# A change to a kernel

A Trainium2 kernel in raw Bass. Each change is traced through the code before it is run; then its result is given, and at the end why.

## The inputs

From the reference program:

~~~python
D_MODEL = 1024
BATCH = 1
SEQ = 512
DEPTH = 1
DEC_BATCH = 8
DEC_SEQ = 16
PAST_LEN = 512
CHUNK = 64
D_CONV = 1024
CONV_W = 3
N_RET_HEADS = 4
RET_DK = 256
RET_DV = 512
D_RET_QK = N_RET_HEADS * RET_DK
D_RET_V = N_RET_HEADS * RET_DV
D_FF = 2816
ROPE_BASE = 10000.0
LN_EPS = 1e-5
GN_EPS = 1e-6
ALPHA = (2 * DEPTH) ** 0.25
BETA = (8 * DEPTH) ** -0.25
SPLITS = (D_CONV, D_CONV, D_CONV, D_RET_QK, D_RET_QK, D_RET_V, D_RET_V, D_MODEL, D_MODEL)
D_IN = sum(SPLITS)
kernel_name = "hybrid_shortconv_retention_macaron_deepnorm_step"
_drawn_inputs = setup_inputs
def setup_inputs(seed: int = 0) -> dict:
    key = jax.random.key(seed)
    ks = jax.random.split(key, 24)
    f32 = jnp.float32
    def nrm(k, shape, scale):
        return jax.random.normal(k, shape, f32) * scale
    def gain(k):
        return 1.0 + nrm(k, (DEPTH, D_MODEL), 0.02)
    def bias(k):
        return nrm(k, (DEPTH, D_MODEL), 0.02)
    col_scale = jnp.concatenate([
        jnp.full((n,), BETA if i in (2, 5) else 1.0, f32) for i, n in enumerate(SPLITS)])
    return {
        "x_prompt": nrm(ks[0], (BATCH, SEQ, D_MODEL), 1.0),
        "x_sample": nrm(ks[1], (DEC_BATCH, DEC_SEQ, D_MODEL), 1.0),
        "cache_conv": nrm(ks[2], (DEPTH, DEC_BATCH, CONV_W - 1, D_CONV), 1.0),
        "state_ret": nrm(ks[3], (DEPTH, DEC_BATCH, N_RET_HEADS, RET_DK, RET_DV), 1.0),
        "ln1_g": gain(ks[4]),
        "ln1_b": bias(ks[5]),
        "ffn1_w_up": nrm(ks[6], (DEPTH, D_MODEL, 2 * D_FF), D_MODEL ** -0.5),
        "ffn1_w_down": nrm(ks[7], (DEPTH, D_FF, D_MODEL), BETA * D_FF ** -0.5),
        "w_in": nrm(ks[8], (DEPTH, D_MODEL, D_IN), D_MODEL ** -0.5) * col_scale,
        "conv_w": nrm(ks[9], (DEPTH, CONV_W, D_CONV), CONV_W ** -0.5),
        "w_conv_br": nrm(ks[10], (DEPTH, D_CONV, D_MODEL), BETA * D_CONV ** -0.5),
        "w_ret_br": nrm(ks[11], (DEPTH, D_RET_V, D_MODEL), BETA * D_RET_V ** -0.5),
        "w_out": nrm(ks[12], (DEPTH, D_MODEL, D_MODEL), BETA * D_MODEL ** -0.5),
        "ln2_g": gain(ks[13]),
        "ln2_b": bias(ks[14]),
        "ffn2_w_up": nrm(ks[15], (DEPTH, D_MODEL, 2 * D_FF), D_MODEL ** -0.5),
        "ffn2_w_down": nrm(ks[16], (DEPTH, D_FF, D_MODEL), BETA * D_FF ** -0.5),
        "ln3_g": gain(ks[17]),
        "ln3_b": bias(ks[18]),
    }
def setup_inputs(seed=0):
    import zlib
    import numpy as np
    out = dict(_drawn_inputs(seed))
    spreads = {}
    factors = {'ln2_g': 2.717, 'ln2_b': 2.836, 'ln3_g': 2.875, 'ln3_b': 2.903}
    for name, (base, spread) in spreads.items():
        noise = np.random.default_rng([zlib.crc32(name.encode()), seed]).standard_normal(out[name].shape)
        drawn = base * np.exp(spread * noise) if base else spread * noise
        out[name] = __import__('jax').numpy.asarray(drawn.astype(out[name].dtype))
    for name, factor in factors.items():
        out[name] = (out[name] * factor).astype(out[name].dtype)
    return out
~~~

## The kernel

This version passes the check below. Parts that the changes do not touch are left out, as marked.

~~~python
from contextlib import ExitStack
import concourse.bass as bass
import numpy as np
from concourse import mybir
D = 1024
NP, NS_, TS = 512, 8, 16
NT = NP + NS_ * TS
TT = NT // 128
PT = NP // 128
HALF = NT // 2
KT = D // 128
D_FF = 2816
FT = D_FF // 128
PAIRS = 10
GROUPS = (2, 4, 4, 4, 4, 4)
H, DK, DV = 4, 256, 512
PAST_LEN = 512
ALPHA = 2.0 ** 0.25
# ... lines 19 to 26 stand in the diff
FFN_CHUNKS = 4 + FT
QUADS = 2 * PAIRS
NQRAW = 2
HEAD_CHUNKS = 12
# ... lines 31 to 59 left out
class Count:
    def __init__(self, at=0):
        self.at = at
    def __call__(self, more=0):
        return self.at + more
    def past(self, n):
        return self.at >= n
    def add(self, k=1):
        self.at += k
A11, S12, A12, S3, A22, S4 = range(6)
SLOT = {A11: 0, S12: 1, A12: 3, S3: 4, A22: 5, S4: 6}
def operand_order(stage):
    order = [(0, what) for what in range(6)]
    quads, group = QUAD_COUNT[stage], QUAD_GROUP[stage]
    for q in range(quads):
        starts, ends = q % group == 0, q % group == group - 1
        if starts and q + 1 < quads:
            order.append((q + 1, A11))
        if q + 1 < quads:
            order += [(q + 1, S12), (q + 1, A12), (q + 1, S3)]
            if not ends and q + 2 < quads:
                order.append((q + 2, A11))
# ... lines 82 to 84 left out
PLACE = [{item: n for n, item in enumerate(operand_order(stage))} for stage in range(3)]
P1, P6, P7, P4 = range(4)
def chain_order(stage):
    order = []
    quads, group = QUAD_COUNT[stage], QUAD_GROUP[stage]
    for q in range(quads):
        if q % group == 0:
            order.append((q, P1))
        order += [(q, P6), (q, P7)]
        if q % group != group - 1:
            order.append((q + 1, P1))
        order.append((q, P4))
    assert len(order) == len(set(order)) == 4 * quads
    return order
LINK = [{item: n for n, item in enumerate(chain_order(stage))} for stage in range(3)]
# ... lines 100 to 104 left out
    return local(n) + more >= QUAD_COUNT[stage_of(n)]
def chained(n, product):
    stage = stage_of(n)
    return 4 * QUAD_START[stage] + LINK[stage][local(n), product] + 1
# ... lines 109 to 114 stand in the diff
    f32, f32r = mybir.dt.float32, mybir.dt.float32r
    ALU, ACT = mybir.AluOpType, mybir.ActivationFunctionType
    ctx = ExitStack()
    with ctx:
        def sb(name, shape, dt=f32):
            return ctx.enter_context(nc.sbuf_tensor(name, shape, dt))
        def sem(name):
            return ctx.enter_context(nc.semaphore(name))
        z = sb("z", [128, TT, D])
        xh_at = (nc.sbuf_base + 31) // 32 * 32
        xh = sb("xh", [128, KT, NT], f32r)
        xl_at = (nc.sbuf_base + 31) // 32 * 32
        xl = sb("xl", [128, KT, NT], f32r)
# ... lines 128 to 133 left out
        mv = sb("mv", [128, TT + 1, 2])
# ... lines 135 to 167 left out
        xin = Region(h_at).take("xin", [128, KT, NT])
# ... lines 169 to 215 left out
        ps = ctx.enter_context(nc.psum_tensor("ps", [128, 8, 512], f32))
# ... lines 217 to 229 left out
        psum_full, psum_free = sem("psum_full"), sem("psum_free")
# ... lines 231 to 239 left out
        gate_r_in, mix_in = ([sem(f"{name}{i}") for i in range(KT // 2)] for name in ("gate_r_in", "mix_in"))
        merged_sum, merged_hi, merged_ready = sem("merged_sum"), sem("merged_hi"), sem("merged_ready")
        dve_step = sem("dve_step")
        act_done = sem("act_done")
# ... lines 244 to 250 stand in the diff
        packed = sem("packed")
        keys_masked = sem("keys_masked")
        conv_ready = sem("conv_ready")
        state_in = [sem(f"state_in{i}") for i in range(4)]
# ... lines 255 to 258 left out
        def cols(k, w, of):
            return of[:, k * w:(k + 1) * w]
# ... lines 261 to 274 left out
        def pair(b):
            return ps[:, b:b + 2, 0:HALF]
# ... lines 277 to 280 left out
        def gated_parts(n):
            dp, pt = (n // 2, n % 2) if n < 4 else (n - 4, None)
            dvs = slice(2 * dp, 2 * dp + 2)
            if n < 4:
                def part(t):
                    return t[:, dvs, 256 * pt:256 * pt + 256].rearrange("p k (t r) -> p t k r", t=2)
                tmp = ogt[:, 512 * pt:512 * pt + 512].rearrange("p (t k r) -> p t k r", t=2, k=2)
                return part(ogh), part(ogl), tmp, part(sg)
# ... lines 289 to 296 left out
        def _(sync):
            ck, qk = Count(), Count()
# ... lines 299 to 305 left out
            def load_quad(stage):
# ... lines 307 to 309 left out
                for part, what in ((0, S3), (1, A22)):
# ... lines 311 to 313 left out
                    sync.dma_start(qraw[:, slot, :], a["quads"][2 * n + part]).then_inc(quad_loaded[slot], 16)
                qk.add()
            def load_x(n):
                half, ks = X_PIECES[n]
                c, f = slice(half * HALF, (half + 1) * HALF), slice(ks[0], ks[-1] + 1)
                sync.dma_start(xin[:, f, c], a["x_T"][:, f, c]).then_inc(x_in[n], 16)
# ... lines 320 to 389 left out
            assert (ck.at, qk.at) == (CHUNKS, sum(QUAD_COUNT))
        @block.gpsimd
        def _(pool):
            ck, hk, qk = Count(FIRST_HI), Count(FIRST_HI), Count()
            def high(n):
                while hk.at < min(n, CHUNKS):
                    c = hk.at
                    if c >= NSPL:
                        pool.wait_ge(chunk_used, c - NSPL + 1)
                    pool.dma_start(wh[:, c % NSPL, :], a["weights"][c]).then_inc(hi_loaded[c % NSPL], 16)
                    hk.add()
            def low():
                c = ck.at
                high(c + 1)
                r = c % NSPL
                pool.wait_ge(raw_loaded[r], 16 * (c // NSPL + 1))
                pool.wait_ge(hi_loaded[r], 16 * (c // NSPL + 1 - len(range(r, FIRST_HI, NSPL))))
                pool.tensor_tensor(wl[:, r, :], raw[:, r, :], wh[:, r, :].bitcast(f32),
                                   ALU.subtract).then_inc(chunk_split, 1)
                ck.add()
            def sums(stage):
                n = qk.at
                if n == QUAD_START[stage] + QUAD_COUNT[stage]:
# ... lines 413 to 421 left out
                    pool.wait_ge(quad_ready, operand(n - 1, S3))
                pool.tensor_tensor(qs[:, 2, :], qraw[:, c0, 0:512], qraw[:, c0, 512:1024],
                                   ALU.add).then_inc(pool_sums, 1)
                qk.add()
# ... lines 426 to 431 stand in the diff
                sums(2 * k)
                if k == 1:
                    high(ck(2))
                    low()
                high(ck(2))
                low()
                low()
                sums(2 * k)
                for g in range(1, len(GROUPS)):
                    high(ck(3))
                    for _ in range(3):
                        sums(2 * k)
                        low()
                    sums(2 * k)
# ... lines 446 to 454 stand in the diff
                    low()
                for _ in range(len(PROJECTIONS) - 5):
                    sums(1)
            ffn(0)
            projections()
            for _ in range(KT - 1 + H * HEAD_CHUNKS + KT - 1):
                high(ck(2))
                low()
            low()
            ffn(1)
        @block.tensor
        def _(pe):
            ck, bk, hr, zr, hd, kc = (Count() for _ in range(6))
# ... lines 468 to 484 left out
            def chunk():
                s = ck.at % NSPL
                ck.add()
                if ck() > FIRST_HI:
                    pe.wait_ge(chunk_split, ck(-FIRST_HI))
                elif ck() > 1:
                    pe.wait_ge(first_low, ck(1))
                return s
            def idle_products(n, b):
                for _ in range(n):
                    mm(ps[:, b, 0:HALF], ones[:, 0:128], ones[:, :], True, True)
            def unit(w_of, x_hi, x_lo, kts, x_wait=None, skipped=0):
                b = bank(2)
                for half in range(2):
                    c = slice(half * HALF, (half + 1) * HALF)
                    for k in range(kts):
                        if x_wait:
                            x_wait(half, k)
# ... lines 503 to 513 stand in the diff
                        if half == 1:
                            last.then_inc(psum_full, 2)
                            owed[0] = chunk_each
            def unit_of_chunk(x_hi=xh, x_lo=xl, x_wait=None):
                s = chunk()
                unit(lambda k: (cols(k, 128, wh[:, s, :]), cols(k, 128, wl[:, s, :])), x_hi, x_lo, KT, x_wait)
                owed[0] = True
            def natural(n_chunks, l_hi, l_lo, before=None, ends_stage=False, led=None):
                b0 = bk.at - LEAD if led is not None else bk.at
                def product(s, k, t):
# ... lines 524 to 526 left out
                    last = mm3(ps[:, (b0 + t) % 8, :], (l_hi[:, k, tok], l_lo[:, k, tok]),
                               (cols(kk, 512, wh[:, s, :]), cols(kk, 512, wl[:, s, :])),
                               k == 0, k == 2 * n_chunks - 1)
                    if k == 2 * n_chunks - 1:
                        last.then_inc(psum_full, 1)
                for c in range(n_chunks - 3 * ends_stage):
                    leads = led is not None and c == 0
                    s = led if leads else chunk()
# ... lines 535 to 540 left out
                if ends_stage:
                    slots = []
                    for tiles in (range(EARLY), range(EARLY, TT)):
                        for n in range(3):
                            c = n_chunks - 3 + n
                            if tiles[0] == 0:
                                slots.append(chunk())
                                before(2 * c + 1)
                            for t in tiles:
                                for kk in range(2):
                                    product(slots[n], 2 * c + kk, t)
                            owed[0] = tiles[0] > 0
            def last_down(led, h0):
                b0 = bk.at - LEAD
                def product(s, half, k, t):
                    at = (t + 3 * half) if t < EARLY else 2 * EARLY + 2 * half + (t - EARLY)
# ... lines 557 to 559 left out
                    last = mm3(ps[:, (b0 + at) % 8, :], (hh[:, k, tok], hl[:, k, tok]),
                               (cols(kk, 512, wh[:, s, :]), cols(kk, 512, wl[:, s, :])), k == 0, k == 3)
                    if k == 3:
                        last.then_inc(psum_full, 1)
# ... lines 564 to 578 left out
            def first_down():
                slots, b0 = [], bk.at
                def product(n, t, k):
                    tok = slice(t * 128, (t + 1) * 128)
                    last = mm3(ps[:, (b0 + n * TT + t) % 8, :], (hh[:, k, tok], hl[:, k, tok]),
                               (cols(k, 512, wh[:, slots[n], :]), cols(k, 512, wl[:, slots[n], :])), k == 0, k == 1)
                    if k == 1:
                        last.then_inc(psum_full, 1)
# ... lines 587 to 611 left out
            def product(bank_at, slot, x, start):
                for k in range(4):
                    last = mm3(ps[:, bank_at, 0:HALF], (cols(k, 128, wqh[:, slot, :]), cols(k, 128, wql[:, slot, :])),
                               (x[0][:, k, :], x[1][:, k, :]), start and k == 0, k == 3, adds=not start)
                return last
            first_half, second_half = slice(0, HALF), slice(HALF, NT)
            b11 = xh[:, 0:4, first_half], xl[:, 0:4, first_half]
            b21 = xh[:, 4:8, first_half], xl[:, 4:8, first_half]
            b22 = xh[:, 4:8, second_half], xl[:, 4:8, second_half]
# ... lines 621 to 627 left out
            def quad(n):
# ... lines 629 to 645 left out
                elif stage_of(n) != 1:
# ... lines 647 to 659 left out
                    pe.wait_ge(first_low, k // 4 + 1)
            def ffn(first):
                if not first:
                    first_units()
# ... lines 664 to 672 stand in the diff
                    led = None
                    if g:
                        for q in range(4):
                            led = quad(n)
# ... lines 677 to 680 left out
                    elif g < len(GROUPS) - 1:
                        for half in range(2):
                            natural(tiles // 2, hh, hl, lambda k: pe.wait_ge(h_ready, h0 + k + 1),
                                    led=None if half else led)
                    else:
# ... lines 686 to 691 stand in the diff
                        b = bank()
                        if q == 0 and t == EARLY - 1:
                            idle_products(IDLE_TILE, b)
# ... lines 695 to 725 stand in the diff
                    last = nc.tensor.transpose(cols(k, 128, ps[:, b, :]), src, ident[:, :])
                    if owed[0]:
                        owed[0] = False
                        last.then_inc(chunk_used, 1)
                last.then_inc(psum_full, 1)
# ... lines 731 to 733 left out
            def state_products(group, slots):
                for bb in slots:
                    kc.add()
                    pe.wait_ge(keys_masked, kc())
                    for d in range(2):
                        b = bank()
                        last = mm(ps[:, b, :], km[:, bb, d * 128:(d + 1) * 128],
                                  vp[:, (4 * group + bb) // 2, :], True, True)
                    last.then_inc(psum_full, 2)
            def cross(group, i):
# ... lines 744 to 746 left out
                for d in range(2):
                    for bb in range(4):
                        s = 16 * (4 * group + bb)
                        mm(ps[32 * bb:32 * bb + 32, b, :], qx[:, d, s:s + 32], cols(d, DV, state[:, bb, :]),
                           d == 0, False)
                for bb in range(4):
                    s = SC0[4] + 16 * (4 * group + bb)
                    last = mm(ps[32 * bb:32 * bb + 32, b, :], sc[:, s:s + 32], vs[:, :], False, True)
                last.then_inc(psum_full, 1)
            def head(i):
                u0 = bk.at
                natural(4, xh, xl)
# ... lines 759 to 761 left out
                for j in range(TT):
# ... lines 763 to 766 left out
                    for d in range(2):
                        last = mm3(ps[:, b, at:at + n], (kh[:, d, kt], kl[:, d, kt]),
                                   (qh[:, d, q0:q0 + n], ql[:, d, q0:q0 + n]), d == 0, d == 1)
                    if j != 3:
                        last.then_inc(psum_full, 1)
                for _ in range(2):
# ... lines 773 to 776 left out
                for t in range(PT):
                    b = bank()
                    for j in range(t + 1):
                        c = SC0[j] + (t - j) * 128
                        last = mm3(ps[:, b, :], (sch[:, c:c + 128], scl[:, c:c + 128]),
                                   (vh[:, j, :], vl[:, j, :]), j == 0, j == t)
                    last.then_inc(psum_full, 1)
# ... lines 784 to 791 left out
                for dp in range(2):
                    for t in range(0, PT, 2):
                        transposed([cols(2 * dp + k, 128, on[:, 1 + t + n, :]) for n in range(2) for k in range(2)])
                for dp in range(2):
                    transposed([cols(2 * dp + k, 128, o) for k in range(2) for o in (on[:, 0, :], on5[:, :])])
                for d in range(2):
                    b = bank()
                    c = slice(d * 128, (d + 1) * 128)
                    for j in range(PT):
                        last = mm3(ps[:, b, :], (knh[:, j, c], knl[:, j, c]), (vh[:, j, :], vl[:, j, :]),
                                   j == 0, j == PT - 1)
                    last.then_inc(psum_full, 1)
                assert bk.at - u0 == U_OUT
                for m in range(4):
                    s = chunk()
                    w_ofs = [lambda k, u=u: (cols(2 * k + u, 128, wh[:, s, :]), cols(2 * k + u, 128, wl[:, s, :]))
                             for u in range(2)]
                    if m == 0:
                        bank(4)
                        by_halves(bk.at - 4, w_ofs, (ogh, ogl), 4, lambda half: head_wait())
                    else:
                        for w_of in w_ofs:
                            unit(w_of, ogh, ogl, 4, skipped=SKIPPED if m == 3 and w_of is w_ofs[1] else 0)
                    owed[0] = True
                    if m == 0:
                        state_products(1, (2, 3))
                bk.add(SKIPPED)
# ... lines 819 to 825 stand in the diff
                    quad(PROJ + q)
                for _ in range(2):
                    unit_of_chunk()
                unit_of_chunk(zh, zl, lambda half, k: pe.wait_ge(conv_ready, k + 1))
                for _ in range(KT - 1):
# ... lines 831 to 838 left out
            for half in range(2):
                natural(4, xh, xl, lambda k: pe.wait_ge(merged_ready, k + 1), ends_stage=half == 1)
            begin_stage()
            ffn(False)
# ... lines 843 to 849 stand in the diff
                ins.then_inc(act_done, 1)
            def copy(out, in_, **kw):
                return nc.scalar.activation(out, in_, ACT.Copy, **kw)
            def full(n=1):
                b = bk.at % 8
                bk.add(n)
                act.wait_ge(psum_full, bk())
                return b
# ... lines 858 to 860 left out
            def quad_hi_part(n, what):
# ... lines 862 to 868 left out
                hi.add()
                assert hi.at == operand(n, what)
                copy(quad_slot(wqh, what), quad_source(n, what)).then_inc(quad_hi, 1)
            def chain_copy(n, product, out, **kw):
                act.wait_ge(chain_full, chained(n, product))
                copy(out, ps[:, roles[n][0], 0:HALF], **kw).then_inc(chain_copied, 1)
            def first_copy(n):
                chain_copy(n, P1, pu[:, n % 2, 0, :])
            def plain_hi(n):
                act.wait_ge(plain_summed, n + 1)
                result(copy(hh[:, n % 2, :], h32[:, :]))
            def x_hi_parts(stage):
                for j, t in enumerate((0, 2, 1, 3)):
                    act.wait_ge(t_summed, 4 * stage + j + 1)
                    copy(th[:, t, :], t32[:, t, :]).then_inc(t_hi, 1)
            def window(ffn):
# ... lines 885 to 888 left out
                b = full(2)
# ... lines 890 to 901 left out
            def gate(n):
# ... lines 903 to 914 left out
                else:
                    at = 2 * (m // 2 % 2)
                    act.wait_ge(h_summed, m // 2 + 1)
                    copy(by_tile(hh[:, at:at + 2, :]), c).then_inc(h_hi, 1)
            def quad(n):
# ... lines 920 to 932 left out
                chain_copy(n, P7, pu[:, n % 2, 2, :], scale=-1.0)
# ... lines 934 to 941 left out
                chain_copy(n, P4, c[:, 2, :], scale=-1.0)
                if prepares:
                    quad_hi_part(n + 1, A22)
                full(banks_of(n))
# ... lines 946 to 956 left out
            def roots(c0, c1):
                root.add()
                act.wait_ge(root_asked, root())
                result(nc.scalar.activation(rt[:, 1, c0:c1], rt[:, 0, c0:c1], ACT.Sqrt))
            def roots_and_to_T():
                for tiles in (range(EARLY), range(EARLY, TT)):
# ... lines 963 to 975 stand in the diff
                act.dma_start(xin[:, f, c], a["x_T"][:, f, c]).then_inc(x_in[n], 16)
            def first_hi_part(c, part=slice(0, D)):
                act.wait_ge(raw_loaded[c % NSPL], 16 * (c // NSPL + 1))
                copy(wh[:, c % NSPL, part], raw[:, c % NSPL, part]).then_inc(first_hi, 1)
            for n, (half, ks) in enumerate(X_PIECES):
                c, f = slice(half * HALF, (half + 1) * HALF), slice(ks[0], ks[-1] + 1)
                act.wait_ge(x_in[n], 16)
                result(copy(xh[:, f, c], xin[:, f, c]))
# ... lines 984 to 997 left out
            act.wait_ge(z_ready, TT)
# ... lines 999 to 1012 left out
            def unit_gate(out):
                b = full(2)
                nc.scalar.activation(two(out), pair(b), ACT.Sigmoid).then_inc(gate_made, 1)
            def projections():
# ... lines 1017 to 1028 left out
                for k in range(KT):
                    act.wait_ge(conv_made, k // 2 + 1)
                    copy(zh[:, k, :], yr[:, k, :]).then_inc(conv_hi, 1)
# ... lines 1032 to 1047 left out
            def merge_hi(ms):
                for m in ms:
                    act.wait_ge(merged_sum, m + 1)
                    copy(xh[:, m, :], yr[:, m, :]).then_inc(merged_hi, 1)
# ... lines 1052 to 1056 left out
            def masked_keys(group):
                for bb in range(4):
                    st = 4 * group + bb
                    copy(km[:, bb, :], kp[:, st // 2, :].bitcast(f32),
                         scale=odd_even[:, st % 2:st % 2 + 1]).then_inc(keys_masked, 1)
# ... lines 1062 to 1067 left out
            def head(i):
# ... lines 1069 to 1110 left out
                for n in range(6):
                    act.wait_ge(psum_free, bk(1))
                    hi, _, tmp, _ = gated_parts(n)
# ... lines 1114 to 1140 left out
            act.wait_ge(z_ready, 2 * TT)
# ... lines 1142 to 1144 left out
            roots(EARLY, TT)
            for t in range(TT):
                act.wait_ge(z_ready, 2 * TT + t + 1)
# ... lines 1148 to 1155 left out
        def _(dve):
            bk, ad, st, hr, zr, root, lo = (Count() for _ in range(7))
            V = nc.vector
# ... lines 1159 to 1163 left out
            def full(n=1):
                b = bk.at % 8
                bk.add(n)
                dve.wait_ge(psum_full, bk())
                return b
            def act_result(n=1):
                ad.add(n)
                dve.wait_ge(act_done, ad())
            def tt(out, x, y, op):
                return V.tensor_tensor(out, x, y, op)
            def split(hi, lo, x):
                step(V.tensor_copy(hi, x))
                after()
                return tt(lo, x, hi.bitcast(f32), ALU.subtract)
            def quad_lo_part(n, what):
# ... lines 1179 to 1181 left out
                tt(quad_slot(wql, what), quad_source(n, what), quad_slot(wqh, what).bitcast(f32),
                   ALU.subtract).then_inc(quad_ready, 1)
# ... lines 1184 to 1188 left out
            def fourth_sum(n):
                dve.wait_ge(dve_sums, 2 * n + 1)
                if n:
                    dve.wait_ge(quad_ready, operand(n - 1, S4))
# ... lines 1193 to 1199 stand in the diff
                t0 = 4 * stage
                tt(n1, b11, b12, ALU.subtract).then_inc(t_summed, 1)
                tt(t3, b22, b12, ALU.subtract).then_inc(t_summed, 1)
                dve.wait_ge(t_summed, t0 + 1)
                V.scalar_tensor_tensor(out=n2, in0=n1, scalar=-1.0, in1=b22, op0=ALU.mult,
                                       op1=ALU.subtract).then_inc(t_summed, 1)
                dve.wait_ge(t_summed, t0 + 3)
                V.scalar_tensor_tensor(out=t4, in0=n2, scalar=-1.0, in1=b21, op0=ALU.mult,
                                       op1=ALU.subtract).then_inc(t_summed, 1)
            def x_lo_parts(stage):
                dve.wait_ge(t_summed, 4 * stage + 4)
                for j, t in enumerate((0, 2, 1, 3)):
                    dve.wait_ge(t_hi, 4 * stage + j + 1)
                    tt(tl[:, t, :], t32[:, t, :], th[:, t, :].bitcast(f32), ALU.subtract).then_inc(t_ready, 1)
            def plain_tile(u):
                act_result()
                b = full(2)
# ... lines 1217 to 1219 left out
                b = full(2)
                tt(two(h32[:, :]), pair(b), s, ALU.mult).then_inc(psum_free, 2)
                dve.wait_ge(psum_free, bk())
                V.memset(mv[:, TT, 0:1], 0.0).then_inc(plain_summed, 1)
                act_result()
                tt(hl[:, u, :], h32[:, :], hh[:, u, :].bitcast(f32), ALU.subtract).then_inc(h_ready, 1)
            def h_lo_part(n):
# ... lines 1227 to 1230 left out
                tt(by_tile(hl[:, at:at + 2, :]), quad_tile(1), by_tile(h.bitcast(f32)),
                   ALU.subtract).then_inc(h_ready, 2)
# ... lines 1233 to 1236 left out
            def conv_prompt(j, m):
# ... lines 1238 to 1240 left out
                step(V.tensor_scalar(y[:, 0:NP], u[:, 0:NP], conv_weight(2, c), None, ALU.mult))
                for n in (1, 0):
                    late = 2 - n
                    after()
                    step(V.scalar_tensor_tensor(out=y[:, late:NP], in0=u[:, 0:NP - late], scalar=conv_weight(n, c),
                                                in1=y[:, late:NP], op0=ALU.mult, op1=ALU.add))
            def conv_sample(j):
# ... lines 1248 to 1253 left out
                for n in (1, 0):
                    late = 2 - n
# ... lines 1256 to 1284 left out
            def quad(n):
# ... lines 1286 to 1288 left out
                _, y, w = bank_roles(bk.at % 8)
# ... lines 1290 to 1309 left out
                tt(c[:, 3, :], pu[:, n % 2, 2, :], ps[:, w, 0:HALF], ALU.subtract).then_inc(c22_made, 1)
# ... lines 1311 to 1319 left out
                tt(c[:, 0:2, :], pu[:, n % 2, 0:2, :], ps[:, y:y + 2, 0:HALF], ALU.add).then_inc(psum_free, banks_of(n))
# ... lines 1321 to 1330 left out
            def banks_freed(n):
                bk.add(n)
                V.memset(mv[:, TT, 0:1], 0.0).then_inc(psum_free, n)
            def projections():
# ... lines 1335 to 1353 left out
                for k in range(KT):
                    dve.wait_ge(conv_hi, k + 1)
                    tt(zl[:, k, :], yr[:, k, :], zh[:, k, :].bitcast(f32), ALU.subtract).then_inc(conv_ready, 1)
# ... lines 1357 to 1390 left out
            def down(scale, half, tiles=range(TT), residual=z):
                for t in tiles:
                    b = full()
                    zt = cols(half, 512, z[:, t, :])
                    V.scalar_tensor_tensor(out=zt, in0=ps[:, b, :], scalar=scale, in1=cols(half, 512, residual[:, t, :]),
                                           op0=ALU.mult, op1=ALU.add).then_inc(psum_free, 1)
                dve.wait_ge(psum_free, bk())
            def inv_root(c0, c1, eps):
                var, r, inv, t = mv[:, c0:c1, 1], rt[:, 1, c0:c1], rt[:, 2, c0:c1], rt[:, 3, c0:c1]
                root.add()
                V.tensor_scalar(rt[:, 0, c0:c1], var, eps, None, ALU.add).then_inc(root_asked, 1)
                act_result()
                step(V.reciprocal(inv, r))
# ... lines 1404 to 1408 left out
                step(V.tensor_scalar(t, t, -0.5, 1.5, ALU.mult, ALU.add))
# ... lines 1410 to 1412 left out
            def moments(half, tiles):
                for t in tiles:
                    step(V.bn_stats(stats[:, t, 6 * half:6 * half + 6], cols(half, 512, z[:, t, :])))
            def inv_deviation(tiles):
                after()
                for t in tiles:
                    step(V.bn_aggr(mv[:, t, :], stats[:, t, :]))
                after()
                inv_root(tiles[0], tiles[-1] + 1, LN_EPS / ALPHA ** 2)
            def scale_and_shift(tiles):
                for t in tiles:
                    step(V.scalar_tensor_tensor(out=z[:, t, :], in0=z[:, t, :], scalar=mv[:, t, 0:1],
                                                in1=lng[:, :], op0=ALU.subtract, op1=ALU.mult))
                    after()
                    V.scalar_tensor_tensor(out=z[:, t, :], in0=z[:, t, :], scalar=rt[:, 2, t:t + 1],
                                           in1=lnb[:, :], op0=ALU.mult, op1=ALU.add).then_inc(z_ready, 1)
            def end_stage(k, scale, transpose=True, after_ffn=True):
                early, late = range(EARLY), range(EARLY, TT)
                if not after_ffn:
                    moments(0, range(TT))
                else:
                    for t in early:
                        down(scale, 0, [t])
                        moments(0, [t])
                residual = z if after_ffn else z_kept
                for t in early:
                    down(scale, 1, [t], residual)
                    moments(1, [t])
                inv_deviation(early)
                dve.wait_ge(ln_in, 32 * k)
# ... lines 1443 to 1452 stand in the diff
                inv_deviation(late)
# ... lines 1454 to 1467 stand in the diff
                   ALU.subtract).then_inc(first_low, 1)
            V.memset(ones[:, :].bitcast(f32), 1.0).then_inc(ones_made, 1)
            for n, (half, ks) in enumerate(X_PIECES):
                c, f = slice(half * HALF, (half + 1) * HALF), slice(ks[0], ks[-1] + 1)
                act_result()
                tt(xl[:, f, c], xin[:, f, c], xh[:, f, c].bitcast(f32), ALU.subtract).then_inc(x_ready, 1)
# ... lines 1474 to 1481 left out
            step(V.memset(qx[:, :, 128:144], 0.0))
            step(V.memset(sc[:, 1408:1424], 0.0))
            step(V.memset(vp[96:128, :, :].bitcast(f32), 0.0))
            step(V.memset(kp[96:128, :, :].bitcast(f32), 0.0))
            dve.wait_ge(rope_in, 32)
            def rotate(raw_tile):
# ... lines 1488 to 1493 left out
                step(tt(rot[:, 0, :], rope[:, 0, :], rot[:, 0, :], ALU.subtract))
# ... lines 1495 to 1499 left out
            def normalise(b, c, out):
                V.tensor_scalar(out, ps[:, b, :], mv[:, c, 0:1], rt[:, 2, c:c + 1],
                                ALU.subtract, ALU.mult).then_inc(psum_free, 1)
            def signal_head():
                after()
                V.memset(rt[:, 3, 5:6], 0.0).then_inc(head_ready, 1)
            def gated(n):
                b = full()
                _, _, tmp, silu = gated_parts(n)
                if n < 4:
                    tt(tmp, ps[:, b, :].rearrange("p (t k r) -> p t k r", t=2, k=2), silu,
                       ALU.mult).then_inc(psum_free, 1)
                else:
                    tt(tmp.rearrange("p k (s r) -> p k s r", s=NS_),
                       ps[:, b, :].rearrange("p (k s r) -> p k s r", k=2, s=NS_)[:, :, :, 0:TS],
                       silu.rearrange("p k (s r) -> p k s r", s=NS_), ALU.mult).then_inc(psum_free, 1)
            def gated_lo(n):
                act_result()
                hi, lo, tmp, _ = gated_parts(n)
                step(tt(lo, tmp, hi.bitcast(f32), ALU.subtract))
            def head(i):
# ... lines 1521 to 1529 left out
                for t in range(TT):
                    b = full()
                    act_result(1 if t < PT else 2)
                    hi, lo = (vh[:, t, :], vl[:, t, :]) if t < PT else (v4[0][:, :], v4[1][:, :])
                    tt(lo, ps[:, b, :], hi.bitcast(f32), ALU.subtract).then_inc(psum_free, 1)
                for t in range(TT):
                    full()
                    act_result()
                    hi, lo = (knh[:, t, :], knl[:, t, :]) if t < PT else (k4[0][:, :], k4[1][:, :])
                    split(hi, lo, kd[:, t % 2, :]).then_inc(psum_free, 1)
# ... lines 1540 to 1587 left out
                for half in range(2):
                    act_result()
                    s, b = cols(half, HALF, sg[:, 3, :]), full()
                    tt(s, ps[:, b, 0:HALF], s, ALU.mult).then_inc(psum_free, 1)
# ... lines 1592 to 1610 left out
                for d in range(2):
                    b = full()
                    V.tensor_copy(sp[:, d, :], ps[:, b, :]).then_inc(psum_free, 1)
# ... lines 1614 to 1630 left out
                def merge_lo(m):
                    dve.wait_ge(merged_hi, m + 1)
                    tt(xl[:, m, :], yr[:, m, :], xh[:, m, :].bitcast(f32), ALU.subtract).then_inc(merged_ready, 1)
# ... lines 1634 to 1669 left out
def decay_tables():
# ... lines 1671 to 1674 left out
    scale = f(DK ** -0.5)
# ... lines 1676 to 1689 left out
    half = DK // 2
# ... lines 1691 to 1717 left out
        for tiles in GROUPS:
# ... lines 1719 to 1730 left out
    for first, units in (("gc", (0, 1)), ("gr", (0, 1, 6, 7))):
# ... lines 1732 to 1741 left out
    for half in range(2):
# ... lines 1743 to 1790 left out
~~~

## The check

Each version is built for the chip and then run in the instruction-level simulator with its race detector on. The run must end, and the outputs must be finite and agree with the reference within bounds. A version can fail by a data race, a semaphore race, a deadlock, NaN or inf, wrong values, a read of memory that it has not written, or a refusal by the build. The simulator fills memory that was never written with NaN and refuses most reads of bytes that still belong to an earlier tile.

## Change 1, to the kernel above

~~~diff
--- before.py
+++ after.py
@@ -19,8 +19,9 @@
 LN_EPS, GN_EPS = 1e-5, 1e-6
 ROPE_BASE = 10000.0
 EARLY = 3
+FIRST_UNITS = 3
 FIRST_HI = 4
-IDLE_START, IDLE_FOURTH, IDLE_TILE, IDLE_UNITS, IDLE_LATE = 45, 18, 24, 8, 14
+IDLE_START, IDLE_TILE, IDLE_UNITS, IDLE_LATE = 24, 8, 12, 14
 LEAD = 1
 X_PIECES = [(half, range(k, k + 2)) for half in range(2) for k in range(0, KT, 2)]
 NSPL = 3
@@ -109,6 +110,9 @@
 def operand(n, what):
     stage = stage_of(n)
     return 6 * QUAD_START[stage] + PLACE[stage][local(n), what] + 1
+def transposed_bank(b, t, q):
+    n = 2 * (t - EARLY) + q
+    return b if t < EARLY else (b + 5 + n) % 8
 def bank_roles(b):
     return (0, 6, 7) if b == 6 else (b, (b + 1) % 8, (b + 2) % 8)
 def build_layer(nc, a):
@@ -244,7 +248,7 @@
         x_ready = sem("x_ready")
         h_ready = sem("h_ready")
         plain_summed = sem("plain_summed")
-        x_kept = sem("x_kept")
+        x_kept, x_low = sem("x_kept"), sem("x_low")
         z_ready = sem("z_ready")
         root_asked = sem("root_asked")
         head_ready = sem("head_ready")
@@ -426,6 +430,7 @@
             def ffn(k):
                 if k == 1:
                     high(ck(3))
+                    pool.wait_ge(z_ready, TT + EARLY)
                     low()
                     low()
                     low()
@@ -446,9 +451,13 @@
                     low()
             def projections():
                 sums(1)
-                for _ in range(4):
-                    high(ck(2))
-                    low()
+                high(ck(3))
+                pool.wait_ge(z_ready, EARLY)
+                low()
+                low()
+                low()
+                high(ck(2))
+                low()
                 sums(1)
                 for _ in range(3):
                     sums(1)
@@ -503,11 +512,13 @@
                         last = mm3(ps[:, b + half, 0:HALF], w_of(k), (x_hi[:, k, c], x_lo[:, k, c]),
                                    k == 0, k == kts - 1)
                     last.then_inc(psum_full, 1 + (skipped if half else 0))
-            def by_halves(own, w_ofs, x, kts, before_half, chunk_each=False):
+            def by_halves(own, w_ofs, x, kts, before_half, chunk_each=False, before_unit=None):
                 for half in range(2):
                     before_half(half)
                     c = slice(half * HALF, (half + 1) * HALF)
                     for u, w_of in enumerate(w_ofs):
+                        if before_unit:
+                            before_unit(half, u)
                         for k in range(kts):
                             last = mm3(ps[:, (own + 2 * u) % 8 + half, 0:HALF], w_of(k),
                                        (x[0][:, k, c], x[1][:, k, c]), k == 0, k == kts - 1)
@@ -664,9 +675,7 @@
                 if first:
                     pe.wait_ge(ones_made, 1)
                     idle_products(IDLE_START, 0)
-                for u in range(0 if first else 2, 4):
-                    if first and u == 3:
-                        idle_products(IDLE_FOURTH, bk.at % 8)
+                for u in range(0 if first else FIRST_UNITS, 4):
                     unit_of_chunk(x_wait=x_piece if first and u == 0 else None)
                 n = 0 if first else QUAD_START[2]
                 for g, tiles in enumerate(GROUPS):
@@ -686,6 +695,7 @@
                         last_down(led, h0)
                     hr.add(tiles)
             def to_T(tiles):
+                kept = zr.at // TT * 2 * TT
                 for t in tiles:
                     zr.add()
                     for q in range(2):
@@ -695,31 +705,40 @@
                         if q == 0:
                             pe.wait_ge(z_ready, zr())
                         for k in range(4):
-                            last = nc.tensor.transpose(cols(k, 128, ps[:, b, :]),
+                            last = nc.tensor.transpose(cols(k, 128, ps[:, transposed_bank(b, t, q), :]),
                                                        cols(4 * q + k, 128, z[:, t, :]), ident[:, :])
                             if owed[0]:
                                 owed[0] = False
                                 last.then_inc(chunk_used, 1)
                         last.then_inc(psum_full, 1)
                 if tiles[0] == 0:
-                    pe.wait_ge(psum_free, bk(-6))
-                    idle_products(IDLE_UNITS, bk.at % 8)
+                    pe.wait_ge(x_low, kept + 1)
+                    pe.wait_ge(x_kept, kept + 1)
+                    idle_products(IDLE_UNITS, bk(-2 * EARLY) % 8)
                 else:
-                    idle_products(IDLE_LATE, bk(1) % 8)
-                pe.wait_ge(psum_free, bk())
+                    idle_products(IDLE_LATE, bk(-2) % 8)
+                pe.wait_ge(x_low, kept + 2 * (tiles[-1] + 1))
             def begin_stage():
                 to_T(range(EARLY))
                 bk.add(2 * (TT - EARLY))
             def first_units():
-                own = bk.at
+                own, kept = bk.at, (zr.at - EARLY) * 2
                 w_ofs = [lambda k, s=s: (cols(k, 128, wh[:, s, :]), cols(k, 128, wl[:, s, :]))
-                         for s in (chunk(), chunk())]
+                         for s in [chunk() for _ in range(FIRST_UNITS)]]
                 def before_half(half):
                     if half == 1:
                         bk.at = own - 2 * (TT - EARLY)
+                        pe.wait_ge(x_kept, kept + 2 * EARLY)
                         to_T(range(EARLY, TT))
-                        bk.add(4)
-                by_halves(own, w_ofs, (xh, xl), KT, before_half, chunk_each=True)
+                        bk.add(2 * FIRST_UNITS)
+                def before_unit(half, u):
+                    if half == 1:
+                        pe.wait_ge(x_kept, kept + 2 * EARLY + u + 1)
+                    elif u < 2:
+                        pe.wait_ge(x_kept, kept + 2 * u + 3)
+                    else:
+                        pe.wait_ge(psum_free, own - 10)
+                by_halves(own, w_ofs, (xh, xl), KT, before_half, chunk_each=True, before_unit=before_unit)
             def transposed(srcs, done=True):
                 b = bank()
                 for k, src in enumerate(srcs):
@@ -819,7 +838,7 @@
                 state_products(0, range(4))
             def projections():
                 first_units()
-                for _ in range(2):
+                for _ in range(4 - FIRST_UNITS):
                     unit_of_chunk()
                 assert bk.at == PROJ_BANKS
                 for q in range(len(PROJECTIONS)):
@@ -843,7 +862,7 @@
             assert ck.at == CHUNKS
         @block.scalar
         def _(act):
-            bk, root, ad, sn, hi = (Count() for _ in range(5))
+            bk, root, ad, sn, hi, kept = (Count() for _ in range(6))
             roles, merged = {}, {}
             def result(ins):
                 ad.add()
@@ -963,13 +982,18 @@
                     roots(tiles[0], tiles[-1] + 1)
                     to_T(tiles)
             def to_T(tiles):
+                pieces = []
                 for t in tiles:
                     for q in range(2):
-                        b = full()
+                        b = transposed_bank(full(), t, q)
                         part = slice(4 * q, 4 * q + 4), slice(t * 128, (t + 1) * 128)
                         x = four(ps[:, b, :])
-                        copy(xin[:, part[0], part[1]], x).then_inc(x_kept, 1)
                         result(copy(xh[:, part[0], part[1]], x))
+                        pieces.append((part, x))
+                for part, x in pieces:
+                    kept.add()
+                    act.wait_ge(x_low, kept())
+                    copy(xin[:, part[0], part[1]], x).then_inc(x_kept, 1)
             for n in range(1, len(X_PIECES), 2):
                 half, ks = X_PIECES[n]
                 c, f = slice(half * HALF, (half + 1) * HALF), slice(ks[0], ks[-1] + 1)
@@ -1193,7 +1217,6 @@
                 tt(qs[:, 3, :], qs[:, 1, :], quad_source(n, A12), ALU.add).then_inc(dve_sums, 1)
             def x_sums(stage):
                 dve.wait_ge(psum_free, bk())
-                dve.wait_ge(x_kept, 2 * TT * stage)
                 b11, b12 = xin[:, 0:4, 0:HALF], xin[:, 0:4, HALF:NT]
                 b21, b22 = xin[:, 4:8, 0:HALF], xin[:, 4:8, HALF:NT]
                 n1, n2, t3, t4 = (four(t32[:, j, :]) for j in range(4))
@@ -1443,10 +1466,12 @@
                 scale_and_shift(early[:2])
                 if after_ffn:
                     down(scale, 0, late)
-                down(scale, 1, late, residual)
                 scale_and_shift(early[2:])
                 if transpose:
                     to_T(early)
+                down(scale, 1, late, residual)
+                if transpose:
+                    transposed_freed(k, early)
                 if after_ffn:
                     moments(0, late)
                 moments(1, late)
@@ -1454,14 +1479,19 @@
                 scale_and_shift(late)
                 if transpose:
                     to_T(late)
+                    transposed_freed(k, late)
+            def transposed_freed(k, tiles):
+                dve.wait_ge(x_low, 2 * TT * (k - 1) + 2 * (tiles[-1] + 1))
+                dve.wait_ge(x_kept, 2 * TT * (k - 1) + 2 * (tiles[-1] + 1))
+                V.memset(mv[:, TT, 0:1], 0.0).then_inc(psum_free, 2 * len(tiles))
             def to_T(tiles):
                 for t in tiles:
                     for q in range(2):
-                        b = full()
+                        b = transposed_bank(full(), t, q)
                         act_result()
                         part = slice(4 * q, 4 * q + 4), slice(t * 128, (t + 1) * 128)
                         tt(xl[:, part[0], part[1]], ps[:, b, :].rearrange("p (a b) -> p a b", a=4),
-                           xh[:, part[0], part[1]].bitcast(f32), ALU.subtract).then_inc(psum_free, 1)
+                           xh[:, part[0], part[1]].bitcast(f32), ALU.subtract).then_inc(x_low, 1)
             def first_low_part(c, made, part=slice(0, D)):
                 dve.wait_ge(first_hi, made)
                 tt(wl[:, c % NSPL, part], raw[:, c % NSPL, part], wh[:, c % NSPL, part].bitcast(f32),
~~~

### Trace

1. The diff, hunk by hunk.
- Constants: adds `FIRST_UNITS = 3`, removes `IDLE_FOURTH`, changes the idle counts.
- `transposed_bank`: early tiles keep bank b; late tiles use (b+5+n)%8.
- Semaphores: adds `x_low`.
- Pool `ffn` and `projections`: waits on `z_ready`, low parts taken in threes.
- PE `by_halves`: optional `before_unit`.
- PE `ffn`: starts from `FIRST_UNITS`; the `IDLE_FOURTH` block goes.
- PE `to_T`: permuted banks, waits on `x_low` and `x_kept`, other idle banks.
- PE `first_units`: three units, per-unit waits.
- PE `projections`: one plain unit instead of two.
- ACT: counter `kept`; all `xh` copies first, then the `xin` copies behind `x_low`.
- DVE `x_sums`: loses its `x_kept` wait.
- DVE `end_stage`: `down(scale, 1, late, residual)` moves below `to_T(early)`; `transposed_freed` added.
- DVE `to_T`: increments `x_low`, no longer `psum_free`.

2. Constants and unit counts. D=1024, so KT=8; NT=640, TT=5, EARLY=3, HALF=320. Three first units use 6 banks. `range(3, 4)` then runs one more in ffn 2, and `range(4 - FIRST_UNITS)` one in projections. The total stays at four units in each place. NSPL=3 slots hold exactly the three chunks. The counts close.

3. PE banks. Let B be the PE's bank count before `begin_stage`. Early transposes take B..B+5. After `bk.add(4)`, own = B+10. Half 0 of the three units uses banks B+2, B+4, B+6 (mod 8); half 1 uses B+3, B+5, B+7. The late transposes start from counts B+6+n, and `transposed_bank` gives B+11+2n: B+3, B+5, B+7, B+1. Does a late transpose overwrite a half-0 result? No, the sets are disjoint.

4. PE waits on those banks. Half 0, u=0 waits `kept + 3` for piece 2 in bank B+2; u=1 waits `kept + 5` for piece 4 in B+4. For u=2 the wait is `psum_free >= own - 10`, which is B, meaning every down bank is freed. In half 1, `kept + 2 * EARLY + u + 1` names late piece u, in the very bank unit u writes. With `kept = (zr.at - EARLY) * 2` read after the three early tiles, the base is 0 in stage 1 and 10 in stage 2. `zr.at // TT * 2 * TT` in `to_T` also gives 0 and then 10. These close provided that DVE reads the same banks.

5. ACT. `xh` copies of six early pieces come first, each raising `act_done`; then `xin` copy n waits `x_low >= n+1`. DVE piece n waits only for `act_done`, so this pair alone makes no cycle. ACT has a separate bank counter and takes no down banks here.

6. DVE bank counter. Which order do the down banks have? `last_down` uses `at = (t + 3 * half) if t < EARLY else 2 * EARLY + 2 * half + (t - EARLY)`: early half 0 at 0-2, early half 1 at 3-5, late half 0 at 6-7, late half 1 at 8-9. Since the transposes follow, late half 1 has indices B-2 and B-1. The old DVE order consumed those two before `to_T(early)`.
After the change, DVE reaches `to_T(early)` with `bk.at = B-2`. Its `b = bk.at % 8`, unchanged by `transposed_bank` for t<3, makes the six reads come from B-2, B-1, B, B+1, B+2, B+3. PE and ACT mean B..B+5. Thus xl tile 0 is computed from down products of tiles 3 and 4. The following `down` reads B+4 and B+5, which hold transposes of tile 2.

7. Does DVE get through the moved `down`? In `to_T`, every `full()` is met: PE's early transposes need at most `psum_free >= B-2` for reuse, if `bank()` waits for the use eight earlier. That value is reached after late half 0. The six `act_result()` waits are met by ACT's `xh` copies. `x_low` reaches 6, while `psum_free` stays at B-2, since `to_T` no longer raises it.
Now `down(scale, 1, late, residual)`: two `full()` calls take bk from B+4 to B+6, and its two operations raise `psum_free` to B. Its last line is `dve.wait_ge(psum_free, bk())`, a wait for B+6.

8. Who supplies the missing six? They are in `transposed_freed(k, early)`: `V.memset(...).then_inc(psum_free, 2 * len(tiles))`. That memset stands after the wait on the same DVE stream, so it cannot be reached. The banks B..B+5 are credited there and nowhere else in the printed lines. PE proceeds through half 0, because `psum_free >= B` suffices, and then `to_T(range(EARLY, TT))` waits for late `z_ready`. Those increments come from `scale_and_shift(late)`, also behind the stuck DVE wait. The cycle is closed: DVE waits for its own later increment.

9. A second consequence of step 6. PE's `idle_products(IDLE_UNITS, bk(-2 * EARLY) % 8)` writes bank B after `x_low >= 1` and `x_kept >= 1`. DVE piece 2 also reads bank B and signals only at `x_low = 3`. No printed wait orders these two. ACT's `xin` copy of piece n and DVE piece n+2 likewise share a bank without an order; the Trainium skill's PSUM page makes any two engines on one bank and quadrant a collision, reads included. ACT finishes six `xh` copies before its first `xin` copy, so DVE may well be past piece 2 by then. This is an unordered pair that a detector can report before the hang, but actual overlap depends on timing.

10. Remaining places. In pool, `z_ready >= EARLY` and `TT + EARLY` are reached by `scale_and_shift(early)` before the stuck point. The removed `x_kept` wait in `x_sums` is replaced by `psum_free >= bk()`, whose increment follows the `x_kept` wait in `transposed_freed`. Both close.

11. Ranking. The self-wait in the first `end_stage` with transposition is certain on every schedule: `psum_free` can reach only B while DVE waits for B+6. The unordered bank accesses of step 9 come slightly earlier and are the main rival. The wrong values of step 6 never reach an output. The forecast is a deadlock on DVE, with a race report as the alternative.

Verdict before the run: it deadlocks (chance of passing: 4 in 100).

### Result

The version failed with a data race.

~~~text
PsumBankConflict: PSUM bank conflict (core 0): Activation READ(ps) and the earlier DVE READ(ps) both use PSUM bank 0, partitions 0-31, and nothing orders them: the earlier instruction is DVE instruction #342 and engine Activation is only synchronized with DVE instructions through #340.
Prior Instruction I-17341 : DVE TensorTensor wait:S[act_done]>=16 out=[dt.float32r@xl_set+128:[[5120, 128], [640, 4], [1, 128]]] in=[dt.float32@ps_set:[[4096, 128], [1, 512]], dt.float32@xh_set+128:[[5120, 128], [640, 4], [1, 128]]] op=AluOpType.subtract  update:S[x_low]++1
Current Instruction I-14636 : ACT Activation wait:S[x_low]>=1 out=[dt.float32@xin_64_set:[[5120, 128], [640, 4], [1, 128]]] in=[dt.float32@ps_set:[[4096, 128], [1, 512]], 0, 1, 0] func=ActivationFunctionType.Copy  update:S[x_kept]++1
~~~

## Trying a fix

Steps 6 and 9 found it: with DVE two banks behind, its #342 (`act_done`>=16) still reads bank 0, where ACT's first `xin` copy waits only `x_low`>=1. The repair must set `bk` to transpose banks for `to_T(early)`, then back for the moved `down`, also curing step 7's self-wait.

~~~diff
--- before.py
+++ after.py
@@ -1469,7 +1469,10 @@
                 scale_and_shift(early[2:])
                 if transpose:
+                    bk.add(len(late))
                     to_T(early)
+                    bk.add(-len(late) - 2 * len(early))
                 down(scale, 1, late, residual)
                 if transpose:
+                    bk.add(2 * len(early))
                     transposed_freed(k, early)
                 if after_ffn:
~~~

DVE now reads B..B+5 for the transposes and B-2, B-1 for `down`, whose closing wait is for B, which its own increments reach. The count then goes to B+6, matched by the memset's six. PE's wait for `own - 10` guards bank B-2, as the moved order needs. The remaining risk lies in left-out waits in `bank()` and in memory overlaps, or a second race among the permuted banks. Chance of passing: 82 in 100.

The patched version passed the check.

The pass confirms that the shifted `bk` removes the reported conflict and that the kernel then ends with right values. The patched version was not run on a chip. This is a cure: DVE reads the banks that PE filled. The moved `down` stays below `to_T(early)`, with no wait added. The body of `bank()` is left out, so its reuse waits for the early transposes cannot be read here; for them the argument rests on the passing run.

## Why change 1 failed

The rule comes from the message: two engines on one PSUM bank and the same partitions need an order between them, even when both only read. Before the change, DVE took the two late down banks first, so its counter stood at B on entering `to_T(early)`; ACT copied to `xin` before the copy whose `act_done` DVE awaited.

A chip could be harmed by this pair. The Trainium skill's PSUM page makes overlapping ScalarE and VectorE reads of one bank and quadrant a collision; whether these two overlap depends on timing. DVE's reads of the wrong banks in step 6 and the self-wait of steps 7 and 8 do not depend on it.

The trace in hindsight. Step 11 went wrong. Steps 6 and 9 had derived the two-bank shift and the pair later reported, ACT's copy n against DVE's piece n+2. Step 11 then put the wait for B+6 first because it is "certain on every schedule" and called the unordered accesses the "main rival".

Step 9 had said that a detector can report the pair before the hang. Its "actual overlap depends on timing" is true of a chip but gave no reason to rank the pair second. The detector needs no overlap, only a missing order, and the printed lines show that before any run: ACT's wait for one `x_low` reaches only DVE's first piece, and all six pieces of `to_T(early)` precede the `down` whose final wait hangs. The missing order is just as certain, and is met earlier.

Step 10 is also wrong on one wait. With DVE stuck in the first `end_stage`, `z_ready` stops at 3, so pool's wait for `TT + EARLY`, which is 8, is not reached before the stuck point; only the wait for `EARLY` is. The same holds for the `psum_free` wait of an `x_sums` that follows this `end_stage`: it cannot be reached before the `end_stage` ends.

The self-wait of steps 7 and 8 follows from the code, but no run showed it. The patched version does not have it: after the two down operations both `psum_free` and `bk` stand at B. Step 9's PE idle products on bank B are also ordered there, since DVE's first piece now reads B.

To carry over. When a change reorders the consumption of PSUM banks on one engine, recompute that engine's running bank counter at each read against the producer's and the other reader's. A pair left unordered in the same bank can be reported ahead of a hang that stands later on that engine.
